# Hybrid mLSTM and attention block with adaptive modulation and feed-forward

A Trainium2 kernel in Tile, and a series of changes to it. Each change is traced through the code, then its result is given.

The kernel runs 1024 sample rows and 128 prompt rows, as nine tiles of 128, through modulation, input projections, an mLSTM, attention, a merge, layer norms and a feed-forward part. Large products use `mm3`: `split` makes a rounded high part and a low remainder of each operand, and three matmuls accumulate their cross products in PSUM. Modulation vectors come from `mod_mm` and `mod_finish`; `modT` and `sc1p` then scale and shift the transposed rows into `hT`, while `gate_mm` accumulates the gate rows in two halves. PSUM is shared out by tag: "kv", "t", "o" and "s" in `ps1` and "g" in `psg`, and `ctile` rotates over some of these. Dependencies between tile accesses generate the semaphores, and a tile takes over a slot only after the last access of the tile before it.

## The inputs

The reference program's inputs, by name, type and shape:

~~~text
x_prompt: float32 [1, 128, 1024]
x_sample: float32 [1, 1024, 1024]
cache_k: float32 [1, 1, 128, 2, 128]
cache_v: float32 [1, 1, 128, 2, 128]
state_C: float32 [1, 1, 2, 4, 256, 256]
state_n: float32 [1, 1, 2, 4, 256]
state_m: float32 [1, 1, 2, 4]
c: float32 [1, 1024]
c_ctx: float32 [1024]
w_mod: float32 [1, 1024, 6144]
b_mod: float32 [1, 6144]
w_in: float32 [1, 1024, 7696]
b_gates: float32 [1, 16]
mlstm_norm_g: float32 [1, 1024]
q_norm_g: float32 [1, 128]
k_norm_g: float32 [1, 128]
w_bm: float32 [1, 1024, 1024]
w_ba: float32 [1, 1024, 1024]
w_out: float32 [1, 1024, 1024]
ln1_g: float32 [1, 1024]
ln1_b: float32 [1, 1024]
w_up: float32 [1, 1024, 4096]
w_down: float32 [1, 4096, 1024]
ln2_g: float32 [1, 1024]
ln2_b: float32 [1, 1024]
~~~

## The kernel

This version passes the check below. Parts that the changes do not touch are left out, as marked.

~~~python
from contextlib import ExitStack
import numpy as np
import concourse.bass as bass
import concourse.tile as tile
from concourse import mybir
from concourse._compat import with_exitstack
F32 = mybir.dt.float32
F32R = mybir.dt.float32r
AF = mybir.ActivationFunctionType
ALU = mybir.AluOpType
AX = mybir.AxisListType
D = 1024
KT = 8
NT = 9
NS = 8
TB = 384
NTB = 3
NH = 4
DH = 256
DFF = 4096
EPS = 1e-6
ALPHA = 2.0 ** 0.25
NEG = -1e30
RESERVE = 24.0
PRIME = 8
QM, KM, VM, OM, GT, QA, KA, VA, GM, GA = 0, 1024, 2048, 3072, 4096, 4112, 5136, 5392, 5648, 6672
# ... lines 27 to 35 left out
):
    nc = tc.nc
    PSUM = bass.MemoryType.PSUM
# ... lines 39 to 41 left out
    def pool(stack, name, bufs=1, **kw):
        return stack.enter_context(tc.tile_pool(name=name, bufs=bufs, reuse_waits="tile", **kw))
    def f(ap):
        return ap.bitcast(F32)
# ... lines 46 to 50 left out
    def load(out, in_):
        nc.sync.dma_start(out=out, in_=in_)
    def store(out, in_):
        nc.sync.dma_start(out=out, in_=in_)
    def split(hi, lo, src):
        nc.scalar.activation(out=hi, in_=src, func=AF.Copy)
        nc.vector.tensor_tensor(out=lo, in0=src, in1=f(hi), op=ALU.subtract)
    def mm3(out, terms, start=True, stop=True):
        n = len(terms)
        for i, ((ah, al), (bh, bl)) in enumerate(terms):
            nc.tensor.matmul(out, lhsT=ah, rhs=bh, start=start and i == 0, stop=False)
            nc.tensor.matmul(out, lhsT=ah, rhs=bl, start=False, stop=False)
            nc.tensor.matmul(out, lhsT=al, rhs=bh, start=False, stop=stop and i == n - 1)
    def mm3g(out, terms, step, cost):
        n = len(terms)
        for i in range(0, n, step):
            mm3(out, terms[i:i + step], i == 0, i + step >= n)
            yield cost * step * 3
    def wslot(views, shape, wpool=None, tag="w"):
        raw = rp.tile([128, 1024], F32, tag="raw", name="raw")
        rv = raw[:].rearrange("p (k n) -> p k n", n=shape)
        for c0, ap in views:
            load(rv[:, :, c0:c0 + ap.shape[2]], ap)
        wpool = wpool or wp
        hi = wpool.tile([128, 1024], F32R, tag=tag + "h", name="wh")
        lo = wpool.tile([128, 1024], F32R, tag=tag + "l", name="wl")
        split(hi[:], lo[:], raw[:])
        return hi[:].rearrange("p (k n) -> p k n", n=shape), lo[:].rearrange("p (k n) -> p k n", n=shape)
    def kview(w):
        return w.rearrange("(k p) n -> p k n", p=128)
    def w_token(w, cols):
        v = kview(w)
        slots = []
        for q in range(4):
            views, c0 = [], 0
            for a, n in cols:
                views.append((c0, v[:, 2 * q:2 * q + 2, a:a + n]))
                c0 += n
            slots.append(wslot(views, 512))
        return [(slots[k // 2][0][:, k % 2, :], slots[k // 2][1][:, k % 2, :]) for k in range(KT)]
    def w_pair(w, a):
        v = kview(w)
        slots = [wslot([(0, v[:, 4 * q:4 * q + 4, a:a + 256])], 256) for q in range(2)]
        return [[(slots[k // 4][0][:, k % 4, 128 * m:128 * m + 128],
                  slots[k // 4][1][:, k % 4, 128 * m:128 * m + 128]) for k in range(KT)] for m in range(2)]
    def t_alloc():
        hi = tp.tile([128, KT, TB], F32R, tag="t", name="th")
        lo = tp.tile([128, KT, TB], F32R, tag="t", name="tl")
        return hi, lo
    def t_cols(t, k, s):
        o = (s % 3) * 128
        return t[0][:, k, o:o + 128], t[1][:, k, o:o + 128]
    ident = cst.tile([128, 128], F32, name="ident")
    sel = cst.tile([128, 2], F32, name="sel")
    mask = cst.tile([128, 2, 128], F32, name="mask")
    modT = cst.tile([128, 48, 2], F32, name="modT")
    sc1p = cst.tile([128, 8, 2], F32, name="sc1p")
    sc2p = cst.tile([128, 8, 2], F32, name="sc2p")
    bmT = cst.tile([128, 48], F32, name="bmT")
    silu = cst.tile([128, KT, 32], F32, name="silu")
    mg = cst.tile([128, 8], F32, name="mg")
    gq = cst.tile([128, 128], F32, name="gq")
    gk = cst.tile([128, 128], F32, name="gk")
    tmA = cst.tile([128, NT, 4, 4], F32, name="tmA")
    tmW = cst.tile([128, NT, 2, 4], F32, name="tmW")
    dec = cst.tile([128, 2, 4, NT], F32, name="dec")
    mhalf = cst.tile([128, 4], F32, name="mhalf")
    nc.gpsimd.memset(mhalf[:], -0.5)
    gmod = dr.tile([2, 2, 1024], F32, name="gmod")
    def mod_finish(n, ps, mmt, psx, tagx, brow, half=None):
        w = 512 if half is None else 256
        a = 512 * n + (half or 0) * 256
        if ps is not None:
            nc.vector.tensor_copy(out=mmt, in_=ps[:])
        if n // 2 in (2, 5):
            row = psx.tile([128, 512], F32, tag=tagx, name="modrow")
# ... lines 127 to 129 left out
        else:
            nb = w // 128
            b0 = a // 128
            mt = psx.tile([128, 4, 2], F32, tag=tagx, name="modt")
            for j in range(nb):
                nc.tensor.matmul(mt[:, j, :], lhsT=mmt[:, j * 128:j * 128 + 128], rhs=sel[:], start=True, stop=True)
            nc.vector.tensor_tensor(
                out=modT[:, b0:b0 + nb, :], in0=mt[:, 0:nb, :],
                in1=bmT[:, b0:b0 + nb].unsqueeze(2).to_broadcast([128, nb, 2]), op=ALU.add)
    wm = w_mod.rearrange("(p k) n -> p k n", k=KT)
    def xrow(s):
        return x_sample[0, 128 * s:128 * s + 128, :] if s < NS else x_prompt[0]
# ... lines 142 to 145 left out
    fmp = pool(stf, "fmp", 3, side="right")
    ps1 = pool(st1, "ps1", 1, space=PSUM)
    sts = st1.enter_context(ExitStack())
    stgs = [pool(sts, "stg", 2)]
    def gtile(shape=(128, 512)):
        return psg.tile(list(shape), F32, tag="g", name="g")
    def ttile(shape):
        return ps1.tile(list(shape), F32, tag="t", bufs=1, name="pt")
    def modulate(dst, s, srct, scp, sh0, tt):
        g = 0 if s < NS else 1
        for b in range(2):
            pt = tt([128, 4, 128])
            for j in range(4):
                k = 4 * b + j
                nc.tensor.transpose(pt[:, j, :], srct[:, k * 128:k * 128 + 128], ident[:])
            for j in range(4):
                k = 4 * b + j
                if j % 2:
                    nc.scalar.activation(out=dst[:, k, :], in_=pt[:, j, :], func=AF.Identity,
                                         bias=modT[:, sh0 + k, g:g + 1], scale=scp[:, k, g:g + 1])
                else:
                    nc.vector.tensor_scalar(dst[:, k, :], pt[:, j, :], scp[:, k, g:g + 1],
                                            modT[:, sh0 + k, g:g + 1], ALU.mult, ALU.add)
    rot = [0]
    def ctile(shape):
        tag, bufs = (("kv", 2), ("t", 1), ("kv", 2))[rot[0] % 3]
        rot[0] += 1
        return ps1.tile(list(shape), F32, tag=tag, bufs=bufs, name="pc")
    kvd = [[dr.tile([128, 514], F32, name=f"kvd{h}_{s}") for s in range(NT)] for h in range(NH)]
    qd = [[dr.tile([128, 2, TB], F32, name=f"qd{h}_{b}") for b in range(NTB)] for h in range(NH)]
    hmd = [[dr.tile([128, 2, 128], F32, name=f"hmd{h}_{s}") for s in range(NT)] for h in range(NH)]
    ud = dr.tile([2, 2, 4, 1152], F32, name="ud")
    dd = dr.tile([2, 4, NT], F32, name="dd")
    qTd = [[dr.tile([128, 4, 128], F32, name=f"qTd{j}_{s}") for s in range(NT)] for j in range(2)]
    kTd = [dr.tile([128, 2, 128], F32, name=f"kTd{s}") for s in range(NT)]
    vd = [dr.tile([128, 256], F32, name=f"vd{s}") for s in range(NT)]
    gad = {nm: [[dr.tile([128, 2, TB], F32, name=f"{nm}{p}_{b}") for b in range(NTB)] for p in range(4)]
           for nm in ("om", "gm", "ga")}
    pad = [[dr.tile([128, 2, TB], F32, name=f"pa{p}_{b}") for b in range(NTB)] for p in range(4)]
    x1d = [dr.tile([128, D], F32, name=f"x1d{s}") for s in range(NT)]
    bsd = [[dr.tile([128, 2, 258], F32, name=f"bs{h}_{s}") for s in range(NS)] for h in range(NH)]
    C512, C384 = 0.2135, 0.16
    def proj_kv(h):
        w = w_token(w_in, [(KM + 256 * h, 256), (VM + 256 * h, 256)])
        yield 0
        for s in range(NT):
            g = gtile()
            yield from mm3g(g[:], [(t_cols(hT[s // 3], k, s), w[k]) for k in range(KT)], 2, C512)
            kv = stgs[-1].tile([128, 514], F32, tag="kv", name="kvs")
            nc.scalar.activation(out=kv[:, 0:512], in_=g[:], func=AF.Copy)
            nc.gpsimd.memset(kv[:, 512:513], 1.0)
            nc.gpsimd.memset(kv[:, 513:514], 0.0)
            store(kvd[h][s][:], kv[:])
    def proj_pair(a, dst):
        w = w_pair(w_in, a)
        yield 0
        for b in range(NTB):
            for m in range(2):
                g = gtile()
                yield from mm3g(g[:, 0:TB], [(w[m][k], (hT[b][0][:, k, :], hT[b][1][:, k, :])) for k in range(KT)], 2, C384)
                st = fmp.tile([128, TB], F32, tag="fm", name="fm")
                nc.scalar.activation(out=st[:], in_=g[:, 0:TB], func=AF.Copy)
                store(dst[b][:, m, :], st[:])
    def mod_late(n, half):
        a = 512 * n + 256 * half
        ps = gtile((128, 256))
        for q in range(2):
            raw = rp.tile([128, 1024], F32, tag="raw", name="raw")
            rv = raw[:].rearrange("p (k n) -> p k n", n=256)
            load(rv, wm[:, 4 * q:4 * q + 4, a:a + 256])
            for k in range(4):
                nc.tensor.matmul(ps[32 * k:32 * k + 32, :], lhsT=silu[:, 4 * q + k, :], rhs=rv[:, k, :], start=q == 0, stop=q == 1)
            yield 0.5
        brow = None
        if n // 2 in (2, 5):
            brow = stgs[-1].tile([128, 514], F32, tag="kv", name="brow")[0:2, 0:256]
            load(brow, b_mod[0, a:a + 256].partition_broadcast(2))
        mmt = stgs[-1].tile([128, 514], F32, tag="kv", name="mmt")[:, 0:256]
        nc.vector.tensor_copy(out=mmt, in_=ps[:])
        yield 0
        yield 0
        mod_finish(n, None, mmt, ps1, "t", brow, half)
    def run(gen):
        for _ in gen:
            pass
    hT = [t_alloc() for _ in range(NTB)]
    gw = ctx.enter_context(ExitStack())
    gwp = pool(gw, "gwp", 1)
    wgr = gwp.tile([128, KT, 16], F32, name="wgr")
    wgh = gwp.tile([128, KT, 4, 32], F32R, name="wgh")
    wgl = gwp.tile([128, KT, 4, 32], F32R, name="wgl")
    IG = gwp.tile([36, 1152], F32, name="IG")
    FF = gwp.tile([36, 1152], F32, name="FF")
    bg = gwp.tile([128, 1], F32, name="bg")
    m0 = gwp.tile([36, 1], F32, name="m0")
    nc.gpsimd.memset(silu[:], 0.0)
    nc.gpsimd.memset(m0[:], 0.0)
    nc.gpsimd.memset(IG[:], 0.0)
    nc.gpsimd.memset(FF[:], 0.0)
    def gate_mm(g, b, ks, start, stop):
        mm3(g[:, 0:TB], [((wgh[:, k, :, :].rearrange("p g r -> p (g r)"), wgl[:, k, :, :].rearrange("p g r -> p (g r)")),
                          (hT[b][0][:, k, :], hT[b][1][:, k, :])) for k in ks], start, stop)
    with ExitStack() as s0:
        p0 = pool(s0, "p0", 1)
        cT = p0.tile([128, KT, 2], F32, name="cT")
        load(cT[:, :, 0:1], c.rearrange("b (p k) -> p k b", k=KT))
        load(cT[:, :, 1:2], c_ctx.rearrange("(p k o) -> p k o", k=KT, o=1))
        sg = p0.tile([128, KT, 2], F32, name="sg")
        nc.scalar.activation(out=sg[:], in_=cT[:], func=AF.Sigmoid)
        nc.vector.tensor_tensor(out=silu[:, :, 0:2], in0=cT[:], in1=sg[:], op=ALU.mult)
        bml = p0.tile([48, 128], F32, name="bml")
        def mod_load(n, q):
            ch = p0.tile([128, 4, 512], F32, tag="ch", bufs=4, name="ch")
            load(ch[:], wm[:, 4 * q:4 * q + 4, 512 * n:512 * n + 512])
            return ch
        def mod_mm(n, chs):
            ps = ps1.tile([128, 512], F32, tag="kv", bufs=2, name="pm")
            for q in range(2):
                for k in range(4):
                    nc.tensor.matmul(ps[32 * k:32 * k + 32, :], lhsT=silu[:, 4 * q + k, :], rhs=chs[q][:, k, :],
                                     start=q == 0, stop=q == 1)
            mmt = p0.tile([128, 4, 128], F32, tag="hf", bufs=2, name="mmt")[:].rearrange("p a b -> p (a b)")
            mod_finish(n, ps, mmt, ps1, "t", None)
        c0 = [mod_load(0, q) for q in range(2)]
        load(sel[:], k_sel)
        load(bml[:], b_mod[0].rearrange("(j p) -> j p", p=128))
        load(ident[:], k_ident)
        c2 = [mod_load(2, q) for q in range(2)]
        load(wgr[:], kview(w_in)[:, :, GT:GT + 16])
        for j, src in enumerate((0, 8, 4, 12)):
            load(bg[32 * j:32 * j + 4, :], b_gates[0, src:src + 4].rearrange("(p o) -> p o", o=1))
        for d in range(2):
# ... lines 278 to 284 left out
        wz = p0.tile([128, D], F32, tag="xt", bufs=2, name="wz")[:].rearrange("p (k j r) -> p k j r", k=KT, j=4)
        nc.gpsimd.memset(wz, 0.0)
        for j, src in enumerate((0, 8, 4, 12)):
            nc.gpsimd.tensor_copy(out=wz[:, :, j, 0:4], in_=wgr[:, :, src:src + 4])
        split(wgh[:], wgl[:], wz)
        xT = p0.tile([128, 4, 1152], F32, name="xT")
        for s in range(NT):
            g = 0 if s < NS else 1
            o = (s % 3) * 128
            xt = p0.tile([128, D], F32, tag="xt", bufs=2, name="xt")
            load(xt[:], xrow(s))
            hf = p0.tile([128, 4, 128], F32, tag="hf", bufs=2, name="hf")
            for b in range(2):
                pt = ctile([128, 4, 128])
                for j in range(4):
                    k = 4 * b + j
                    nc.tensor.transpose(pt[:, j, :], xt[:, k * 128:k * 128 + 128], ident[:])
                if b:
                    nc.scalar.activation(out=xT[:, :, 128 * s:128 * s + 128], in_=pt[:], func=AF.Copy)
                    continue
                for j in range(4):
                    if j % 2:
                        nc.scalar.activation(out=hf[:, j, :], in_=pt[:, j, :], func=AF.Identity,
                                             bias=modT[:, j, g:g + 1], scale=sc1p[:, j, g:g + 1])
                    else:
                        nc.vector.tensor_scalar(hf[:, j, :], pt[:, j, :], sc1p[:, j, g:g + 1],
                                                modT[:, j, g:g + 1], ALU.mult, ALU.add)
            split(hT[s // 3][0][:, 0:4, o:o + 128], hT[s // 3][1][:, 0:4, o:o + 128], hf[:])
        c1 = [mod_load(1, q) for q in range(2)]
        c3 = [mod_load(3, q) for q in range(2)]
        kv0 = proj_kv(0)
        next(kv0)
        go = ps1.tile([128, 2, 512], F32, tag="o", bufs=1, name="go")
        gs = ps1.tile([128, 512], F32, tag="s", bufs=1, name="gs")
        gg = [go[:, 0, :], go[:, 1, :], gs[:]]
        for b in range(2):
            gate_mm(gg[b], b, range(4), True, False)
        mod_mm(1, c1)
        mod_mm(3, c3)
        gate_mm(gg[2], 2, range(4), True, False)
        nc.vector.tensor_scalar(sc1p[:, 4:8, :], modT[:, 12:16, :], 1.0, None, ALU.add)
        for b in range(NTB):
            cuts = ((0, TB, 0),) if b < 2 else ((0, 256, 0), (256, TB, 1))
            for k in range(4, KT):
                hf = p0.tile([128, 4, 128], F32, tag="hf", bufs=2, name="hf")[:].rearrange("p a b -> p (a b)")
                for lo_, hi_, g in cuts:
                    src = xT[:, k - 4, b * TB + lo_:b * TB + hi_]
                    if k < 6:
                        nc.vector.tensor_scalar(hf[:, lo_:hi_], src, sc1p[:, k, g:g + 1], modT[:, k, g:g + 1],
                                                ALU.mult, ALU.add)
                    else:
                        nc.scalar.activation(out=hf[:, lo_:hi_], in_=src, func=AF.Identity,
                                             bias=modT[:, k, g:g + 1], scale=sc1p[:, k, g:g + 1])
                split(hT[b][0][:, k, :], hT[b][1][:, k, :], hf[:, 0:TB])
            gate_mm(gg[b], b, range(4, KT), False, True)
    load(mask[:], k_mask)
    load(mg[:], mlstm_norm_g[0].rearrange("(k p) -> p k", p=128))
    load(gq[:], q_norm_g.partition_broadcast(128).rearrange("p o d -> p (o d)"))
    load(gk[:], k_norm_g.partition_broadcast(128).rearrange("p o d -> p (o d)"))
    nc.gpsimd.tensor_scalar(gq[:], gq[:], float(128.0 ** -0.5), None, ALU.mult)
    with ExitStack() as sg_:
        gp = pool(sg_, "gp", 1)
        T1 = gp.tile([36, 1152], F32, name="T1")
        BB = gp.tile([36, 1152], F32, name="BB")
        MM = gp.tile([36, 1152], F32, name="MM")
        MI = gp.tile([36, NT], F32, name="MI")
        K1 = gp.tile([128, 1152], F32, name="K1")
        K2 = gp.tile([64, 1152], F32, name="K2")
        UW = gp.tile([36, 2, 1152], F32, name="UW")
        nc.gpsimd.memset(K2[:], 1.0)
        nc.gpsimd.memset(K2[:].rearrange("p (c t) -> p c t", t=128)[:, :, 0:1], 0.0)
        nc.gpsimd.memset(K1[:], 0.0)
        for b in range(NTB):
            g = gg[b]
            for j, dst in enumerate((IG, FF)):
                r = 64 * j
                nc.vector.tensor_scalar(dst[0:4, b * TB:b * TB + TB], g[r:r + 4, 0:TB], bg[r:r + 4, :], None, ALU.add)
                r += 32
                if b < 2:
                    nc.vector.tensor_scalar(dst[32:36, 1024 - (b + 1) * TB:1024 - b * TB], g[r:r + 4, 0:TB][:, ::-1],
                                            bg[r:r + 4, :], None, ALU.add)
                else:
                    nc.vector.tensor_scalar(dst[32:36, 0:256], g[r:r + 4, 0:256][:, ::-1], bg[r:r + 4, :], None, ALU.add)
                    nc.vector.tensor_scalar(dst[32:36, 1024:1152], g[r:r + 4, 256:384][:, ::-1], bg[r:r + 4, :], None, ALU.add)
        run(kv0)
        run(proj_pair(QM, qd[0]))
        def cv(ap):
            return ap.rearrange("p (c t) -> p c t", t=128)
        nc.vector.scalar_tensor_tensor(out=T1[:], in0=FF[:], scalar=-1.0, in1=FF[:], op0=ALU.mult, op1=ALU.min)
# ... lines 374 to 380 left out
        nc.vector.tensor_tensor(out=BB[:], in0=BB[:], in1=MM[:], op=ALU.subtract)
        nc.gpsimd.tensor_copy(out=MI[:, 0:1], in_=m0[:])
        nc.gpsimd.tensor_copy(out=MI[:, 1:8], in_=cv(MM[:])[:, 0:7, 127])
        nc.gpsimd.memset(MI[:, 8:9], 0.0)
        for d in range(2):
            store(o_m[0, 0, d].rearrange("(p o) -> p o", o=1), MM[32 * d:32 * d + 4, 1151:1152])
        def nat(dst, r, op):
            op(dst[r:r + 4, :], slice(0, 4), slice(0, 1152))
        def rows(src, dst, r0, op):
            op(dst[r0:r0 + 4], src[0:4, :])
            op(dst[r0 + 32:r0 + 36, 0:1024][:, ::-1], src[32:36, 0:1024])
            op(dst[r0 + 32:r0 + 36, 1024:1152][:, ::-1], src[32:36, 1024:1152])
        def ex(scale):
            return lambda o, i: nc.scalar.activation(out=o, in_=i, func=AF.Exp, scale=scale)
        nc.vector.tensor_tensor(out=cv(T1[:]), in0=cv(BB[:]), in1=MI[:].unsqueeze(2).to_broadcast([36, NT, 128]), op=ALU.add)
        rows(T1, UW[:, 1, :], 0, ex(1.0))
        decs = gp.tile([36, NT], F32, name="decs")
# ... lines 398 to 425 left out
    def mt(shape, tag, bufs=1, dt_=F32):
        return mp.tile(list(shape), dt_, tag=tag, bufs=bufs, name=tag)
    def load_kv(h, s):
        kv = mt([128, 514], "kvt", 2)
        load(kv[:], kvd[h][s][:])
        vh, vl = mt([128, 258], "vh", 2, F32R), mt([128, 258], "vl", 2, F32R)
        split(vh[:], vl[:], kv[:, 256:514])
        return kv, (vh, vl)
    def kv_update(kv, v, h, s, d):
        wk = mt([128, 256], "wk")
        nc.vector.tensor_scalar(wk[:], kv[:, 0:256], tmW[:, s, d, h:h + 1], None, ALU.mult)
        wh, wl = mt([128, 256], "wkh", 2, F32R), mt([128, 256], "wkl", 2, F32R)
        split(wh[:], wl[:], wk[:])
        out = []
        for m in range(2):
            ps = ps1.tile([128, 512], F32, tag="kv", bufs=2, name="kvp")
            sl = slice(128 * m, 128 * m + 128)
            mm3(ps[:, 0:258], [((wh[:, sl], wl[:, sl]), (v[0][:], v[1][:]))])
            out.append(ps)
        return out
    def load_state(dst, h, d):
        load(dst[:, :, 0:256], state_C[0, 0, d, h].rearrange("(k p) e -> p k e", p=128))
        load(dst[:, :, 256:257], state_n[0, 0, d, h].rearrange("(k p o) -> p k o", p=128, o=1))
        nc.gpsimd.memset(dst[:, :, 257:258], 0.0)
    def mlstm(h):
        cur = mt([128, 2, 258], "st", 3)
        load_state(cur, h, 1)
        store(bsd[h][7][:], cur[:])
        for s in range(7, 0, -1):
            kv, v = load_kv(h, s)
            ps = kv_update(kv, v, h, s, 1)
            nxt = mt([128, 2, 258], "st", 3)
            for m in range(2):
                nc.vector.scalar_tensor_tensor(out=nxt[:, m, :], in0=cur[:, m, :], scalar=dec[:, 1, h, 7 - s:8 - s],
                                               in1=ps[m][:, 0:258], op0=ALU.mult, op1=ALU.add)
            cur = nxt
            store(bsd[h][s - 1][:], cur[:])
# ... lines 463 to 466 left out
        def first(s):
            if s % 3 == 0:
                qt = mt([128, 2, TB], "qt", 2)
                load(qt[:], qd[h][s // 3][:])
                qts[s // 3] = qt
            kv, v = load_kv(h, s)
            uw = mt([128, 2, 2, 128], "uw", 2)
            for i in range(2):
                load(uw[:, i, :, :], ud[i, :, h, s * 128:s * 128 + 128].partition_broadcast(128))
            pt = ttile([128, 2, 128])
            for m in range(2):
                nc.tensor.transpose(pt[:, m, :], kv[:, 128 * m:128 * m + 128], ident[:])
            kT = mt([128, 2, 128], "kT", 2)
            nc.scalar.activation(out=kT[:], in_=pt[:], func=AF.Copy, scale=0.0625)
            pm = mt([128, 2, 128], "pm", 2)
            nc.gpsimd.tensor_tensor(out=pm[:], in0=uw[:, 0, :, :], in1=mask[:], op=ALU.add)
            for d in range(2):
                nc.scalar.activation(out=pm[:, d, :], in_=pm[:, d, :], func=AF.Exp, bias=tmA[:, s, d, h:h + 1])
            return kv, v, uw, kT, pm
        nxt_in = first(0)
        yield 1
        for s in range(NT):
            sample = s < NS
            kv, v, uw, kT, pm = nxt_in
            qo = (s % 3) * 128
            q = qts[s // 3][:, :, qo:qo + 128]
            sp = ps1.tile([128, 512], F32, tag="s", bufs=1, name="sp")
            for m in range(2):
                nc.tensor.matmul(sp[:, 0:128], lhsT=kT[:, m, :], rhs=q[:, m, :], start=m == 0, stop=m == 1)
            sT = mt([128, 2, 128], "sT")
            nc.vector.tensor_tensor(out=sT[:], in0=sp[:, 0:128].unsqueeze(1).to_broadcast([128, 2, 128]), in1=pm[:], op=ALU.mult)
            sh, sl = mt([128, 2, 128], "sh", 1, F32R), mt([128, 2, 128], "sl", 1, F32R)
            split(sh[:], sl[:], sT[:])
# ... lines 500 to 516 left out
            op = ps1.tile([128, 2, 512], F32, tag="o", bufs=1, name="op")
            for d in range(2):
                terms = [((sh[:, d, :], sl[:, d, :]), (v[0][:], v[1][:]))]
                if sample:
                    terms += [((qh[:, d, m, :], ql[:, d, m, :]), (sts[d][0][:, m, :], sts[d][1][:, m, :])) for m in range(2)]
                mm3(op[:, d, 0:258], terms)
            r = mt([128, 2], "r", 2)
            nc.vector.tensor_tensor(out=r[:], in0=op[:, :, 256], in1=tmA[:, s, 2:4, h], op=ALU.max)
# ... lines 525 to 532 left out
            nc.scalar.activation(out=jk[:], in_=hs[:], func=AF.Square, scale=0.0625, accum_out=ss[:])
            nc.gpsimd.tensor_scalar(ss[:], ss[:], EPS, None, ALU.add)
            nc.gpsimd.tensor_tensor(out=ss[:], in0=ss[:], in1=mhalf[:, 0:1], op=ALU.pow)
            nc.vector.tensor_scalar(hs[:], hs[:], ss[:], None, ALU.mult)
            yield 1
            if sample:
                if s < NS - 1:
                    ps = kv_update(kv, v, h, s, 0)
                    nxt = mt([128, 2, 258], "st", 3)
                    for m in range(2):
                        nc.vector.scalar_tensor_tensor(out=nxt[:, m, :], in0=fw[:, m, :], scalar=dec[:, 0, h, s:s + 1],
                                                       in1=ps[m][:, 0:258], op0=ALU.mult, op1=ALU.add)
                    fw = nxt
                    yield 1
            else:
                for d in range(2):
                    ps = kv_update(kv, v, h, s, d)
                    fin = mt([128, 2, 258], "st", 3)
                    for m in range(2):
                        nc.scalar.activation(out=fin[:, m, :], in_=ps[m][:, 0:258], func=AF.Copy)
                    store(o_C[0, 0, d, h].rearrange("(k p) e -> p k e", p=128), fin[:, :, 0:256])
                    store(o_n[0, 0, d, h].rearrange("(k p o) -> p k o", p=128, o=1), fin[:, :, 256:257])
# ... lines 555 to 562 left out
            yield 1
    def qk_prep(ps, nh, gain, s, dst, cache_out=None):
        n = nh * 128
        xq = mt([128, 4, 128], "xq", 4)
# ... lines 567 to 591 left out
        def fin():
            pt = ttile([128, 4, 128])
            for i in range(nh):
                nc.tensor.transpose(pt[:, i, :], xq[:, i, :], ident[:])
            qs = mt([128, 4, 128], "qs")
            nc.scalar.activation(out=qs[:, 0:nh, :], in_=pt[:, 0:nh, :], func=AF.Copy)
            store(dst, qs[:, 0:nh, :])
# ... lines 599 to 612 left out
    def proj_q(j):
        yield from tok_prep(QA + 512 * j, lambda g, s: qk_prep(g, 4, gq, s, qTd[j][s][:]))
    def kva(g, s):
        va = mt([128, 256], "va", 1)
        nc.scalar.activation(out=va[:], in_=g[:, 256:512], func=AF.Copy)
        store(vd[s][:], va[:])
        if s == NS:
            store(o_cv[0, 0].rearrange("t h d -> t (h d)"), va[:])
        return qk_prep(g, 2, gk, s, kTd[s][:], o_ck[0, 0] if s == NS else None)
    FT, FP = 9 * 24 * C512, 6 * 24 * C384
# ... lines 623 to 659 left out
    def pull(t):
        while t > 0:
            x = next(fill, None)
            if x is None:
                return
            t -= x
            left[0] -= x
# ... lines 667 to 678 left out
    def at(shape, tag, bufs=1, dt_=F32):
        return ap_.tile(list(shape), dt_, tag=tag, bufs=bufs, name=tag)
    def t2(shape):
        return psg.tile(list(shape), F32, tag="g", name="t2")
    KH = at([128, 2, 1152], "kh", 1, F32R)
    KL = at([128, 2, 1152], "kl", 1, F32R)
    VH = at([128, NT, 256], "vh", 1, F32R)
    VL = at([128, NT, 256], "vl", 1, F32R)
    def prologue():
# ... lines 688 to 716 left out
        pkv.extend([wp.tile([128, 1024], F32R, tag="wh", name="pkh"), wp.tile([128, 1024], F32R, tag="wl", name="pkl")])
        split(pkv[0][:, 0:512], pkv[1][:, 0:512], pf[:, 0:512])
    pkv = []
    def gsplit(hi, lo, src):
        nc.gpsimd.tensor_copy(out=hi, in_=src)
        nc.gpsimd.tensor_tensor(out=lo, in0=src, in1=f(hi), op=ALU.subtract)
    def haT_out(hq, c0, pv):
        done_, n = 0, pv.shape[1]
        while done_ < n:
            b, o = divmod(c0 + done_, TB)
            w = min(n - done_, TB - o)
            split(haT[b][0][:, hq, o:o + w], haT[b][1][:, hq, o:o + w], pv[:, done_:done_ + w])
            done_ += w
    def load_q(hq, s0, n):
        q = at([128, 2, 128], "qf", 2)
        for i in range(n):
            load(q[:, i, :], qTd[hq // 4][s0 + i][:, hq % 4, :])
        return q
    qblk, pblk, pexp = {}, {}, {}
    units = [(b, hq, i) for b in range(4) for hq in range(8) for i in range(2)]
    def att_s(u):
# ... lines 738 to 744 left out
        sa = ps2.tile([128, 2, 512], F32, tag="sa", bufs=2, name="sa")
        sb = ps2.tile([128, 512], F32, tag="sb", bufs=1, name="sb")
        for ch in (2, 0, 1):
            sl = slice(ch * TB, ch * TB + TB)
            out = sb[:, 0:TB] if ch == 2 else sa[:, ch, 0:TB]
            mm3(out, [((qh[:], ql[:]), (KH[:, j, sl], KL[:, j, sl]))])
        nm = at([128, 2], "nm", 3)
        rs = at([128, 2], "rs", 3)
# ... lines 753 to 760 left out
        nc.vector.reciprocal(out=rs[:, 0:1], in_=rs[:, 0:1])
        nc.gpsimd.tensor_scalar(pe[:], pe[:], rs[:, 0:1], 1.0, ALU.mult, ALU.mult)
        pexp[u] = pe
    def att_t(u, g):
        b, hq, i = units[u]
        if i == 0:
            pblk[u // 2, g] = (at([128, 3, 256], "ph", 6, F32R), at([128, 3, 256], "pl", 6, F32R))
        hi, lo = pblk[u // 2, g]
        pt = t2([128, 3, 128])
        for k in range(3):
            kt = 3 * g + k
            nc.tensor.transpose(pt[:, k, :], pexp[u][:, kt * 128:kt * 128 + 128], ident[:])
        split(hi[:, :, i * 128:i * 128 + 128], lo[:, :, i * 128:i * 128 + 128], pt[:])
    def att_v(n):
        b, hq, _ = units[2 * n]
        j = hq // 4
        pv = ps2.tile([128, 512], F32, tag="v", bufs=1, name="pv")
        for kt in range(NT):
            hi, lo = pblk[n, kt // 3]
            sl = slice(128 * j, 128 * j + 128)
            mm3(pv[:, 0:256], [((VH[:, kt, sl], VL[:, kt, sl]), (hi[:, kt % 3, :], lo[:, kt % 3, :]))], kt == 0, kt == NT - 1)
            yield
        haT_out(hq, 256 * b, pv[:, 0:256])
        yield
    def att_prompt(hq):
# ... lines 786 to 790 left out
        sp = t2([128, 512])
        mm3(sp[:, 0:128], [((qh[:], ql[:]), (pkv[0][:, 128 * j:128 * j + 128], pkv[1][:, 128 * j:128 * j + 128]))])
        nm = at([128, 2], "nm", 3)
        rs = at([128, 2], "rs", 3)
# ... lines 795 to 807 left out
        v0 = 256 + 128 * j
        mm3(pv[:, 0:128], [((pkv[0][:, v0:v0 + 128], pkv[1][:, v0:v0 + 128]), (hi, lo))])
        haT_out(hq, 1024, pv[:, 0:128])
        yield
    def prompt_all():
        for hq in range(8):
            yield from att_prompt(hq)
    def step(gen, n):
        for _ in range(n):
            if gen is not None:
                next(gen, None)
# ... lines 819 to 827 left out
    NU = len(units)
# ... lines 829 to 855 left out
    def dt_(shape, tag, bufs=1, ty=F32):
        return dp.tile(list(shape), ty, tag=tag, bufs=bufs, name=tag)
    def g3t(shape=(128, 512)):
        return ps3.tile(list(shape), F32, tag="g", name="g3")
    def t3(shape):
        return ps3t.tile(list(shape), F32, tag="t", name="t3")
    def resident(w, feature):
        v = kview(w)
        out = []
        for q in range(8):
            wpl = wp if q < 4 else xw
            if feature:
                p, half = q // 2, q % 2
                out.append(wslot([(0, v[:, 4 * half:4 * half + 4, 256 * p:256 * p + 256])], 256, wpl))
            else:
                half, kq = q // 4, q % 4
                out.append(wslot([(0, v[:, 2 * kq:2 * kq + 2, 512 * half:512 * half + 512])], 512, wpl))
        return out
    def feat(ws, m, k):
        hi, lo = ws[2 * (m // 2) + k // 4]
        c0 = 128 * (m % 2)
        return hi[:, k % 4, c0:c0 + 128], lo[:, k % 4, c0:c0 + 128]
    wba = resident(w_ba, True)
    for b in range(NTB):
        for p in range(4):
# ... lines 881 to 883 left out
            for m in range(2):
                g = g3t()
                mm3(g[:, 0:TB], [(feat(wba, 2 * p + m, k), (haT[b][0][:, k, :], haT[b][1][:, k, :])) for k in range(KT)])
                nc.vector.tensor_tensor(out=ga[:, m, :], in0=g[:, 0:TB], in1=ga[:, m, :], op=ALU.mult)
            store(pad[p][b][:], ga[:])
    def make_hmo(b, t):
        for h in range(NH):
            om = dt_([128, 2, TB], "m", 8)
            hm = dt_([128, 2, TB], "m", 8)
            load(om[:], gad["om"][h][b][:])
            for i in range(3):
                load(hm[:, :, 128 * i:128 * i + 128], hmd[h][3 * b + i][:])
            nc.scalar.activation(out=om[:], in_=om[:], func=AF.Sigmoid)
            nc.vector.tensor_tensor(out=om[:], in0=om[:], in1=hm[:], op=ALU.mult)
            split(t[0][:, 2 * h:2 * h + 2, :], t[1][:, 2 * h:2 * h + 2, :], om[:])
    def x_alloc():
        return (t2x.tile([128, KT, TB], F32R, tag="x", name="xh"), t2x.tile([128, KT, TB], F32R, tag="x", name="xl"))
# ... lines 901 to 905 left out
    for b in range(NTB):
        mg_ = (t_alloc, x_alloc, t_alloc)[b]()
        mrg.append(mg_)
        for p in range(4):
# ... lines 910 to 914 left out
            for m in range(2):
                g = g3t()
                mm3(g[:, 0:TB], [(feat(wbm, 2 * p + m, k), (hmo[b][0][:, k, :], hmo[b][1][:, k, :])) for k in range(KT)])
                nc.vector.tensor_tensor(out=gm[:, m, :], in0=g[:, 0:TB], in1=gm[:, m, :], op=ALU.mult)
                nc.vector.tensor_tensor(out=gm[:, m, :], in0=gm[:, m, :], in1=pa[:, m, :], op=ALU.add)
                split(mg_[0][:, 2 * p + m, :], mg_[1][:, 2 * p + m, :], gm[:, m, :])
    def ln_stats(st, mk):
        mv = mk([128, 2], "bmv", 2)
        nc.vector.bn_aggr(out=mv[:], in_=st[:].rearrange("p a b -> p (a b)"))
        rs = mk([128, 1], "brs", 2)
        nc.gpsimd.tensor_scalar(rs[:], mv[:, 1:2], EPS, None, ALU.add)
        nc.gpsimd.tensor_tensor(out=rs[:], in0=rs[:], in1=mhalf[:, 0:1], op=ALU.pow)
        return mv, rs
    def layer_norm(y, mk, gain, bias):
        st = mk([128, 2, 6], "bst", 2)
        for i in range(2):
            nc.vector.bn_stats(out=st[:, i, :], in_=y[:, 512 * i:512 * i + 512])
        mv, rs = ln_stats(st, mk)
        nc.vector.tensor_scalar(y, y, mv[:, 0:1], rs[:], ALU.subtract, ALU.mult)
        nc.gpsimd.tensor_tensor(out=y, in0=y, in1=gain, op=ALU.mult)
        nc.vector.tensor_tensor(out=y, in0=y, in1=bias, op=ALU.add)
    x1s = []
    def modulate2(s):
        if s % 3 == 0:
            h2T.append(t_alloc())
        hf = dt_([128, KT, 128], "m", 8)
        modulate(hf, s, x1s[s], sc2p, 24, t3)
        o = (s % 3) * 128
        split(h2T[s // 3][0][:, :, o:o + 128], h2T[s // 3][1][:, :, o:o + 128], hf[:])
    wo = resident(w_out, False)
    l1g = dt_([128, D], "m", 8)
    l1b = dt_([128, D], "m", 8)
    g1t = dt_([128, D], "m", 8)
    load(l1g[:], ln1_g[0].partition_broadcast(128))
    load(l1b[:], ln1_b[0].partition_broadcast(128))
    h2T = []
    for s in range(NT):
# ... lines 952 to 955 left out
        for half in range(2):
            g = g3t()
            terms = []
            for k in range(KT):
                hi, lo = wo[4 * half + k // 2]
                terms.append((t_cols(mrg[s // 3], k, s), (hi[:, k % 2, :], lo[:, k % 2, :])))
            mm3(g[:], terms)
            cs = slice(512 * half, 512 * half + 512)
            yt = dt_([128, 512], "m", 8)
# ... lines 965 to 975 left out
    def ft(shape, tag, bufs=1, ty=F32):
        return fp.tile(list(shape), ty, tag=tag, bufs=bufs, name=tag)
    NFB = DFF // 256
    wdv = kview(w_down)
    def up(fb, mid=None, each=None):
# ... lines 981 to 983 left out
        for b in range(NTB):
            if b == 2 and mid:
                mid()
            for m in range(2):
                g = ps4.tile([128, 512], F32, tag="u", name="u4")
                mm3(g[:, 0:TB], [(w[m][k], (h2T[b][0][:, k, :], h2T[b][1][:, k, :])) for k in range(KT)])
                r = ft([128, 512], "r", 2)[:, 0:TB]
                nc.scalar.activation(out=r, in_=g[:, 0:TB], func=AF.Relu)
# ... lines 992 to 997 left out
    def down(fbs, parts, last):
        ws = [(a, m, wslot([(0, wdv[:, 2 * fb + m:2 * fb + m + 1, :])], 1024)) for fb, a in zip(fbs, parts) for m in range(2)]
        for s in range(NT):
# ... lines 1001 to 1003 left out
            for half in range(2):
                cs = slice(512 * half, 512 * half + 512)
                g = ps4.tile([128, 512], F32, tag="d", name="d4")
                mm3(g[:], [((a[0][:, m, ts_], a[1][:, m, ts_]), (w[0][:, 0, cs], w[1][:, 0, cs])) for a, m, w in ws])
                if fbs[0] == 0:
                    nc.vector.tensor_copy(out=acc[:, s, cs], in_=g[:])
# ... lines 1010 to 1023 left out
    def residual(s):
        if not g2t:
            for g in range(2):
                t = ft([128, D], f"g2{g}")
                load(t[:], gmod[1, g, :].partition_broadcast(128))
                g2t.append(t)
        x1 = ft([128, D], "x1")
        load(x1[:], x1d[s][:])
        y = acc[:, s, :]
        nc.vector.tensor_tensor(out=y, in0=y, in1=g2t[0 if s < NS else 1][:], op=ALU.mult)
        nc.vector.scalar_tensor_tensor(out=y, in0=x1[:], scalar=ALPHA, in1=y, op0=ALU.mult, op1=ALU.add)
    def finish(s, mv, rs):
# ... lines 1036 to 1039 left out
        for i in range(n):
# ... lines 1041 to 1044 left out
            nc.vector.scalar_tensor_tensor(out=y, in0=y, scalar=rs[:], in1=l2g[:, cs], op0=ALU.mult, op1=ALU.mult)
            (nc.gpsimd if s < NS else nc.vector).tensor_tensor(out=y, in0=y, in1=l2b[:, cs], op=ALU.add)
            store(out[:, cs], y)
    a = up(0, lambda: modulate2(NS))
# ... lines 1049 to 1051 left out
    acc = accp.tile([128, NT, D], F32, name="acc")
# ... lines 1053 to 1057 left out
    def some():
        for _ in range(2):
            if todo:
                residual(todo.pop(0))
# ... lines 1062 to 1064 left out
    l2 = tp.tile([128, 2, D], F32, tag="t", name="l2")
# ... lines 1066 to 1069 left out
_INS = ['x_prompt', 'x_sample', 'cache_k', 'cache_v', 'state_C', 'state_n', 'state_m', 'c', 'c_ctx',
        'w_mod', 'b_mod', 'w_in', 'b_gates', 'mlstm_norm_g', 'q_norm_g', 'k_norm_g', 'w_bm', 'w_ba', 'w_out',
        'ln1_g', 'ln1_b', 'w_up', 'w_down', 'ln2_g', 'ln2_b']
_OUTS = [((1, 128, 1024), 'float32'), ((1, 1024, 1024), 'float32'), ((1, 1, 128, 2, 128), 'float32'),
# ... lines 1074 to 1093 left out
def kernel(**inputs):
# ... lines 1095 to 1100 left out
    for name, a in [(k, inputs[k]) for k in _INS] + _constants():
        a = np.ascontiguousarray(a)
        arrays[f"in_{name}_dram"] = a
        args.append(nc.dram_tensor(f"in_{name}_dram", a.shape, _mybir.dt.from_np(a.dtype), kind="ExternalInput").ap())
    for i, (shape, dtype) in enumerate(_OUTS):
        dt = _mybir.dt.from_np(np.dtype(dtype))
        args.append(nc.dram_tensor(f"out_{i}_dram", shape, dt, kind="ExternalOutput").ap())
# ... lines 1108 to 1112 left out
~~~

## The check

Each version is built for the chip and then run in the instruction-level simulator with its race detector on. The run must end, and the outputs must be finite and agree with the reference within bounds. A version can fail by a data race (a PSUM bank conflict among them), a semaphore race, a deadlock, NaN or inf, wrong values, a read of memory that it has not written, or a refusal by the build. The simulator fills memory that was never written with NaN and refuses most reads of bytes that still belong to an earlier tile. Tile gives a tile its slot at its first write; tiles of one tag take their slots in the order in which the code first writes them, while other ready work may be reordered; a deadlock over slots is found when the kernel is built.

## Change 1, to the kernel above

~~~diff
--- before.py
+++ after.py
@@ -168,7 +168,7 @@
                                             modT[:, sh0 + k, g:g + 1], ALU.mult, ALU.add)
     rot = [0]
     def ctile(shape):
-        tag, bufs = (("kv", 2), ("t", 1), ("kv", 2))[rot[0] % 3]
+        tag, bufs = (("kv", 2), ("t", 1), ("kv", 2), ("s", 1))[rot[0] % 4]
         rot[0] += 1
         return ps1.tile(list(shape), F32, tag=tag, bufs=bufs, name="pc")
     kvd = [[dr.tile([128, 514], F32, name=f"kvd{h}_{s}") for s in range(NT)] for h in range(NH)]
@@ -314,9 +314,7 @@
         c3 = [mod_load(3, q) for q in range(2)]
         kv0 = proj_kv(0)
         next(kv0)
-        go = ps1.tile([128, 2, 512], F32, tag="o", bufs=1, name="go")
-        gs = ps1.tile([128, 512], F32, tag="s", bufs=1, name="gs")
-        gg = [go[:, 0, :], go[:, 1, :], gs[:]]
+        gg = [ctile([128, 512]) for _ in range(2)] + [gtile()]
         for b in range(2):
             gate_mm(gg[b], b, range(4), True, False)
         mod_mm(1, c1)
~~~

The change adds the tag "s" to the rotation in `ctile` and takes the three gate accumulators `gg` from two `ctile` calls and one `gtile` call instead of from `go` and `gs`. Two things are to be checked: whether `mod_mm(1, c1)` and `mod_mm(3, c3)` can get their "kv" and "t" slots while `gg` is open, and whether `gg[2]` keeps its "g" slot until its gate rows are read.

The `xt` loop calls `ctile` twice for each of nine `s`, so `rot[0]` is 18 at the `gg` line. Entry 18 % 4 = 2 gives `gg[0]` the tag "kv", and 19 % 4 = 3 gives `gg[1]` the tag "s". One "kv" slot of two stays free. `ps` of `mod_mm(1, c1)` takes it, `nc.vector.tensor_copy(out=mmt, in_=ps[:])` empties it, and `ps` of `mod_mm(3, c3)` follows. The "t" slot last held the `pt` of entry 17, which the copy into `xT` empties. Each `mt` then leaves it after the addition into `modT`. No gate sum is waited for.

`gg[2]` takes a "g" slot. `next(kv0)` stops at `yield 0`, before `proj_kv` calls `gtile`, and `run(kv0)` stands after the loop that reads `g = gg[b]`. So `gg[2]` is written ahead of the projection tiles and is released only after those reads. Each accumulator has its own 2 KiB bank; by the Trainium skill's page on PSUM a starting matmul clears written bits only in its own bank, so the half sums survive.

Verdict: it passes the check.

Result: the version passed the check.

## Change 2, to the kernel above

~~~diff
--- before.py
+++ after.py
@@ -259,7 +259,7 @@
             load(ch[:], wm[:, 4 * q:4 * q + 4, 512 * n:512 * n + 512])
             return ch
         def mod_mm(n, chs):
-            ps = ps1.tile([128, 512], F32, tag="kv", bufs=2, name="pm")
+            ps = ctile([128, 512])
             for q in range(2):
                 for k in range(4):
                     nc.tensor.matmul(ps[32 * k:32 * k + 32, :], lhsT=silu[:, 4 * q + k, :], rhs=chs[q][:, k, :],
~~~

The change makes `mod_mm` take its accumulator `ps` from `ctile` rather than always from the tag "kv". Two things are to be checked: whether `ps`, when it falls on the tag "t", is released before `mod_finish` first writes `mt` there, and whether the shifted rotation leaves every `pt` of the `xt` loop a slot that an earlier tile gives up without waiting on it.

`c0` and `c2` are loaded ahead of the `xt` loop, which reads the columns 0 to 3 of `modT` and `sc1p` that come from them, so two `mod_mm` calls take rotation entries 0 and 1: "kv", then "t". In `mod_finish`, `n // 2` is 0 or 1, so `ps` is read only by `nc.vector.tensor_copy(out=mmt, in_=ps[:])`. The matmuls that write `mt` have `mmt` as `lhsT`, so they follow that copy anyway. The copy needs no "t" slot, and `ps` is released before `mt` is written.

The loop takes entries 2 to 19, that is "kv", "kv", "t" six times. Each `pt` is emptied into `xT` or into `hf`, with columns of `modT` and `sc1p` already written, and `hf` is emptied by `split` into `hT`. None of these reads a later `pt`, so every wait is for an older tile that finishes alone. `mod_mm(1, c1)` and `mod_mm(3, c3)` take entries 20 and 21, both "kv". The gate sums sit in "o" and "s", outside the rotation, so both "kv" slots and the "t" slot are open to them.

Verdict: it passes the check.

Result: the version passed the check.

## Change 3, on top of change 1

~~~diff
--- before.py
+++ after.py
@@ -259,7 +259,7 @@
             load(ch[:], wm[:, 4 * q:4 * q + 4, 512 * n:512 * n + 512])
             return ch
         def mod_mm(n, chs):
-            ps = ps1.tile([128, 512], F32, tag="kv", bufs=2, name="pm")
+            ps = ctile([128, 512])
             for q in range(2):
                 for k in range(4):
                     nc.tensor.matmul(ps[32 * k:32 * k + 32, :], lhsT=silu[:, 4 * q + k, :], rhs=chs[q][:, k, :],
~~~

The change makes `mod_mm` take `ps` from `ctile`, so that its calls advance `rot`, which also picks the tags of `gg[0]` and `gg[1]`. Two things are to be checked: whether the tags of `gg[0]` and `gg[1]` leave `mod_finish` a "t" slot for `mt` before the gate sums close, and whether `ps` in `mod_mm(1, c1)` and `mod_mm(3, c3)` finds a free slot.

`c0` and `c2` are loaded ahead of the `xt` loop, which reads the `modT` and `sc1p` columns made from them, so two `mod_mm` calls take entries 0 and 1 and the loop takes 2 to 19. `gg[0]` gets 20 % 4 = 0, "kv". `gg[1]` gets 21 % 4 = 1, "t", a tag with one slot, and the first `gate_mm` loop writes it ahead of `mod_mm(1, c1)`.

`mt` for `n = 1` then needs that slot. `gg[1]` gives it up after `g = gg[b]` is read, which follows `gate_mm(gg[b], b, range(4, KT), False, True)`. That call reads chunks 4 to 7 of `hT[1]`, split from `hf`, which is computed with `modT[:, k, g:g + 1]` for `k` 4 to 7. Only `mod_finish` with `n = 1` (`b0` = 4, `nb` = 4) writes those columns, and it does so from `mt`. `mt` waits for `gg[1]` and `gg[1]` waits for `mt`.

The `ps` tiles are not the trouble: entry 22 is "kv", where `gg[0]` holds one slot of two, and entry 23 is "s", which the last `pt` has left.

Verdict: it deadlocks.

Result: the version deadlocked.

~~~text
DeadlockException: Deadlock detected!
Tile modt_658 (needed by I-659, InstMatmult from kernel.py::135) is waiting for a slot of tag 't' of pool 'ps1' (bufs=1); all of that tag's slots are held by pc_621.
Tile g_845 (needed by I-846, InstMatmult from kernel.py::61) is waiting for a slot of tag 'g' (without tag= or offset=, a tile's tag is its name) of pool 'psg' (bufs=2); all of that tag's slots are held by g_622, g_815.
Tile raw_1373 (needed by I-1374, InstDMACopy from kernel.py::52) is waiting for a slot of tag 'raw' (without tag= or offset=, a tile's tag is its name) of pool 'rp' (bufs=2); all of that tag's slots are held by raw_1085, raw_1091.
[cut]
~~~

## Change 4, on top of change 1

~~~diff
--- before.py
+++ after.py
@@ -168,7 +168,7 @@
                                             modT[:, sh0 + k, g:g + 1], ALU.mult, ALU.add)
     rot = [0]
     def ctile(shape):
-        tag, bufs = (("kv", 2), ("t", 1), ("kv", 2), ("s", 1))[rot[0] % 4]
+        tag, bufs = (("kv", 2), ("t", 1), ("kv", 2))[rot[0] % 3]
         rot[0] += 1
         return ps1.tile(list(shape), F32, tag=tag, bufs=bufs, name="pc")
     kvd = [[dr.tile([128, 514], F32, name=f"kvd{h}_{s}") for s in range(NT)] for h in range(NH)]
~~~

The change returns `ctile` to its three-entry rotation without the tag "s", while `gg` still comes from two `ctile` calls and one `gtile` call. Two things are to be checked: whether `ps` in `mod_mm` finds a "kv" slot while `gg` is open, and whether `mt` in `mod_finish` can get the one "t" slot before the second half of the gate sums needs `modT`.

The `xt` loop makes eighteen `ctile` calls, so `gg[0]` takes entry 18 % 3 = 0, "kv", and `gg[1]` takes 19 % 3 = 1, "t". `gg[2]` is a `gtile`. `ps` in `mod_mm` has the tag "kv" with two slots; `gg[0]` holds one, and the `pt` tiles have left the other. `mod_mm(1, c1)` therefore gets its `ps` and copies it to `mmt`.

The tag "t" has one slot, and `gate_mm(gg[b], b, range(4), True, False)` with `b` = 1 has written `gg[1]` there before `mod_finish` reaches `mt`. That first half ends with `stop` False; the sum closes in `gate_mm(gg[b], b, range(4, KT), False, True)`, and the rows are read after that. The closing call reads chunks 4 to 7 of `hT[1]`. They come from `hf`, shifted with `modT[:, k, g:g + 1]` for `k` 4 to 7. For `n = 1`, `b0` is 512 // 128 = 4, so `mt` is the sole source of those columns. `mt` cannot be written until `gg[1]` is released, and `gg[1]` cannot be closed until `mt` has been written.

Verdict: it deadlocks.

Result: the version deadlocked.

~~~text
DeadlockException: Deadlock detected!
Tile modt_658 (needed by I-659, InstMatmult from kernel.py::135) is waiting for a slot of tag 't' of pool 'ps1' (bufs=1); all of that tag's slots are held by pc_621.
Tile wh_1087 (needed by I-1089, InstActivation from kernel.py::56) is waiting for a slot of tag 'wh' (without tag= or offset=, a tile's tag is its name) of pool 'wp' (bufs=4); all of that tag's slots are held by wh_595, wh_602, wh_609, wh_616.
Tile raw_1373 (needed by I-1374, InstDMACopy from kernel.py::52) is waiting for a slot of tag 'raw' (without tag= or offset=, a tile's tag is its name) of pool 'rp' (bufs=2); all of that tag's slots are held by raw_1085, raw_1091.
[cut]
~~~

## Change 5, on top of change 2

~~~diff
--- before.py
+++ after.py
@@ -314,9 +314,7 @@
         c3 = [mod_load(3, q) for q in range(2)]
         kv0 = proj_kv(0)
         next(kv0)
-        go = ps1.tile([128, 2, 512], F32, tag="o", bufs=1, name="go")
-        gs = ps1.tile([128, 512], F32, tag="s", bufs=1, name="gs")
-        gg = [go[:, 0, :], go[:, 1, :], gs[:]]
+        gg = [ctile([128, 512]) for _ in range(2)] + [gtile()]
         for b in range(2):
             gate_mm(gg[b], b, range(4), True, False)
         mod_mm(1, c1)
~~~

The change takes `gg` from two `ctile` calls and one `gtile` call instead of from `go` and `gs`, with `mod_mm` drawing on the same rotation. Two things are to be checked: whether `ps` of `mod_mm(1, c1)` and `mod_mm(3, c3)` each get a slot that `gg[0]` and `gg[1]` do not hold, and whether `mt` in `mod_finish` can get the "t" slot.

`c0` and `c2` are consumed by `mod_mm` ahead of the `xt` loop, which reads the modulation columns they give, so those calls use entries 0 and 1 and the loop uses 2 to 19. `gg[0]` gets 20 % 3 = 2 and `gg[1]` gets 21 % 3 = 0, both "kv". With bufs=2 the two open sums hold the whole tag. `ps` of `mod_mm(1, c1)` gets 22 % 3 = 1, "t", which the last `pt` has left. `ps` of `mod_mm(3, c3)` gets 23 % 3 = 2, "kv", and finds no slot.

`gg[0]` and `gg[1]` are released only after their second halves and the gate reads. The second halves read chunks 4 to 7 of `hT`, made with `sc1p[:, k, g:g + 1]`. Those columns are computed from `modT[:, 12:16, :]`, which `mod_finish` with `n = 3` writes out of that same `ps`. The circle closes at the matmul into `ps`.

`mt` for `n = 1` is no obstacle: `ps` leaves "t" at the copy to `mmt`, which `mt` needs first anyway. `mt` for `n = 3` is never reached.

Verdict: it deadlocks.

Result: the version deadlocked.

~~~text
DeadlockException: Deadlock detected!
Tile pc_664 (needed by I-665, InstMatmult from kernel.py::265) is waiting for a slot of tag 'kv' of pool 'ps1' (bufs=2); all of that tag's slots are held by pc_620, pc_621.
Tile wh_1087 (needed by I-1089, InstActivation from kernel.py::56) is waiting for a slot of tag 'wh' (without tag= or offset=, a tile's tag is its name) of pool 'wp' (bufs=4); all of that tag's slots are held by wh_595, wh_602, wh_609, wh_616.
Tile raw_1373 (needed by I-1374, InstDMACopy from kernel.py::52) is waiting for a slot of tag 'raw' (without tag= or offset=, a tile's tag is its name) of pool 'rp' (bufs=2); all of that tag's slots are held by raw_1085, raw_1091.
[cut]
~~~
